# A change to a kernel

A Trainium2 kernel in Tile for eight cores. Each change is traced through the code before it is run; then its result is given, and at the end why.

## The inputs

From the reference program:

~~~python
D_MODEL = 1024
BATCH = 1
SEQ = 256
DEPTH = 2
N_MIXERS = 2
N_HEADS = 8
HEAD_DIM = D_MODEL // N_HEADS
ATTN_WIDTH = N_HEADS * HEAD_DIM
BLOCK = 256
TOPK_BLOCKS = 3
QUERY_CHUNK = 32
CONV_WIDTH = 3
D_FF = int(math.ceil((8 * D_MODEL / 3) / 256) * 256)
N_ATTN_LAYERS = (DEPTH + 1) // 2
N_CONV_LAYERS = DEPTH // 2
EPS = 1e-6
kernel_name = "hybrid_moba_shortconv_adaln"
_drawn_inputs = setup_float32
def setup_float32(seed: int = 0) -> dict:
    key = jax.random.key(0)
    ks = jax.random.split(key, 16)
    f32 = jnp.float32
    nrm = lambda k, shape, s: (jax.random.normal(k, shape, f32) * s)
    return {
        "x": nrm(ks[0], (BATCH, SEQ, D_MODEL), 1.0),
        "c": nrm(ks[1], (BATCH, D_MODEL), 1.0),
        "w_ada": nrm(ks[2], (DEPTH, D_MODEL, 6 * D_MODEL), 0.5 * D_MODEL ** -0.5),
        "b_ada": nrm(ks[3], (DEPTH, 6 * D_MODEL), 0.02),
        "norm_mix": 1.0 + nrm(ks[4], (DEPTH, D_MODEL), 0.02),
        "norm_ffn": 1.0 + nrm(ks[5], (DEPTH, D_MODEL), 0.02),
        "w_qkv": nrm(ks[6], (N_ATTN_LAYERS, D_MODEL, 3 * ATTN_WIDTH), D_MODEL ** -0.5),
        "w_o": nrm(ks[7], (N_ATTN_LAYERS, ATTN_WIDTH, D_MODEL), ATTN_WIDTH ** -0.5),
        "q_gain": 1.0 + nrm(ks[8], (N_ATTN_LAYERS, HEAD_DIM), 0.02),
        "k_gain": 1.0 + nrm(ks[9], (N_ATTN_LAYERS, HEAD_DIM), 0.02),
        "w_in": nrm(ks[10], (N_CONV_LAYERS, D_MODEL, 3 * D_MODEL), D_MODEL ** -0.5),
        "conv_w": nrm(ks[11], (N_CONV_LAYERS, CONV_WIDTH, D_MODEL), CONV_WIDTH ** -0.5),
        "w_out": nrm(ks[12], (N_CONV_LAYERS, D_MODEL, D_MODEL), D_MODEL ** -0.5),
        "w_gate_up": nrm(ks[13], (DEPTH, D_MODEL, 2 * D_FF), D_MODEL ** -0.5),
        "w_down": nrm(ks[14], (DEPTH, D_FF, D_MODEL), D_FF ** -0.5),
    }
def setup_float32(seed=0):
    import zlib
    import numpy as np
    out = dict(_drawn_inputs(seed))
    spreads = {}
    factors = {'norm_mix': 4.619, 'norm_ffn': 6.491, 'q_gain': 8.0, 'k_gain': 8.0}
    for name, (base, spread) in spreads.items():
        noise = np.random.default_rng([zlib.crc32(name.encode()), seed]).standard_normal(out[name].shape)
        drawn = base * np.exp(spread * noise) if base else spread * noise
        out[name] = __import__('jax').numpy.asarray(drawn.astype(out[name].dtype))
    for name, factor in factors.items():
        out[name] = (out[name] * factor).astype(out[name].dtype)
    return out
def setup_inputs():
    return {k: jnp.asarray(v).astype(jnp.bfloat16) for k, v in setup_float32(0).items()}
~~~

## The kernel

This version passes the check below.

~~~python
from concourse import bass, mybir
ALL = ("core_a", "core_b", "hbm")
BF = mybir.dt.bfloat16
F32 = mybir.dt.float32
AF = mybir.ActivationFunctionType
OP = mybir.AluOpType
AX = mybir.AxisListType
EPS = 1e-6
FT = (128, 128, 96)
LNEXP = "natural_log_exp_and_others"
SILU = "silu_and_others"
H = range(2)
def input_shard_spec():
    return {
        "c": (None, ALL),
        "w_ada": (None, ALL, None),
        "w_o": (None, None, ALL),
        "w_out": (None, None, ALL),
        "w_down": (None, ALL, None),
        "conv_w": (None, None, ALL),
    }
def kernel(tc, ins, outs):
    nc = tc.nc
    out = outs[0]
    with (
        tc.sbuf_pool(name="w", bufs=1) as wp,
        tc.sbuf_pool(name="a", bufs=1) as ap,
        tc.sbuf_pool(name="t", bufs=3) as tp,
        tc.sbuf_pool(name="g", bufs=6) as gp,
        tc.psum_pool(name="psA", bufs=4) as psA,
        tc.psum_pool(name="psS", bufs=2) as psS,
        tc.psum_pool(name="psT", bufs=1) as psT,
        tc.psum_pool(name="psW", bufs=1) as psW,
        tc.manual_schedule(),
    ):
        V, S, T, G, Y = nc.vector, nc.scalar, nc.tensor, nc.gpsimd, nc.sync
        def bank():
            return psA.tile([128, 512], F32, name="mm")
        def small():
            return psS.tile([128, 512], F32, name="sm")
        cT = ap.tile([128, 1], BF, name="cT")
        wada = [wp.tile([128, 2048], BF, name=f"wada{i}") for i in range(6)]
        xt = [ap.tile([128, 1024], BF, name=f"xt{h}") for h in H]
        Y.dma_start(out=cT[:], in_=ins["c"].rearrange("o p -> p o"))
        S.dma_start(out=wada[0][:], in_=ins["w_ada"][0, :, 0:2048])
        for h in H:
            Y.dma_start(out=xt[h][:], in_=ins["x"][0, h * 128 : (h + 1) * 128, :])
        epst = ap.tile([128, 1], F32, name="epst")
        V.memset(epst[:], EPS)
        onb = ap.tile([128, 512], BF, name="onb")
        V.memset(onb[:], 1.0)
        onf = ap.tile([128, 128], F32, name="onf")
        V.memset(onf[:], 1.0)
        idf = ap.tile([128, 128], F32, name="idf")
        G.memset(idf[:], 0.0)
        G.affine_select(out=idf[:], in_=idf[:], compare_op=OP.not_equal, fill=1.0, base=0,
                        pattern=[[-1, 128]], channel_multiplier=1)
        negm = ap.tile([128, 128], BF, name="negm")
        G.memset(negm[:], 0.0)
        G.affine_select(out=negm[:], in_=negm[:], compare_op=OP.is_ge, fill=-1e30, base=0,
                        pattern=[[-1, 128]], channel_multiplier=1)
        idb = ap.tile([128, 128], BF, name="idb")
        V.tensor_copy(idb[:], idf[:])
        cu = ap.tile([128, 258], BF, name="cu")
        V.memset(cu[:, 0:2], 0.0)
        vpid = V.partition_id()
        pw = psW.tile([128, 512], F32, name="warm")
        def warm(n):
            for _ in range(n):
                T.matmul(pw[:], lhsT=onb[:, 0:128], rhs=onb[:], start=True, stop=True)
        S.preload_act_table_set(LNEXP)
        prm = ap.tile([128, 128], BF, name="prm")
        prm2 = ap.tile([2, 128], BF, name="prm2")
        prm3 = ap.tile([3, 128], BF, name="prm3")
        Y.dma_start(out=prm[0:96, :], in_=ins["b_ada"].rearrange("l (m f) -> (l m) f", f=128))
        Y.dma_start(out=prm[96:112, :], in_=ins["norm_mix"].rearrange("l (m f) -> (l m) f", f=128))
        Y.dma_start(out=prm[112:128, :], in_=ins["norm_ffn"].rearrange("l (m f) -> (l m) f", f=128))
        e = ap.tile([128, 1], F32, name="e")
        S.activation(e[:], cT[:], AF.Exp, scale=-1.0)
        pid = Y.partition_id()
        wq = [wp.tile([128, 8, 128], BF, name=f"wq{c}") for c in range(3)]
        wo = wp.tile([128, 8, 128], BF, name="wo")
        gu = [[wp.tile([128, 4, 352], BF, name=f"gu{l}_{i}") for i in range(4)] for l in range(2)]
        wd = [[wp.tile([FT[j], 1024], BF, name=f"wd{l}_{j}") for j in range(3)] for l in range(2)]
        win = [wp.tile([128, 8, 128], BF, name=f"win{c}") for c in range(3)]
        wou = wp.tile([128, 8, 128], BF, name="wou")
        flow = []
        def load(dst, src, depth=5, gate=None):
            d = Y.dma_start(out=dst, in_=src)
            sync = mybir.DependencyInfo(mybir.DependencyClass.Sync, mybir.DependencyReason.DATA)
            if len(flow) >= depth:
                tc.add_manual_dep(d.ins, flow[-depth].ins.name, sync, reason="paced load")
            if gate is not None:
                tc.add_manual_dep(d.ins, gate.ins.name, sync, reason="load behind an exchange")
            flow.append(d)
        def load_gu(l, kh, **kw):
            guv = ins["w_gate_up"][l].rearrange("(k p) (c f) -> p k c f", p=128, c=2)
            for c in range(2):
                load(gu[l][c * 2 + kh][:], guv[:, kh * 4 : kh * 4 + 4, c, bass.ds(pid * 352, 352)], **kw)
        def load_wd(l, **kw):
            for j in range(3):
                load(wd[l][j][:], ins["w_down"][l, j * 128 : j * 128 + FT[j], :], **kw)
        def load_cols(dst, src, halves=(0, 1), **kw):
            for kh in halves:
                load(dst[:, kh * 4 : kh * 4 + 4, :], src[:, kh * 4 : kh * 4 + 4, :], **kw)
        def load_ada(i, **kw):
            l, q = divmod(i, 3)
            for p in range(2):
                load(wada[i][:, p * 1024 : p * 1024 + 1024],
                     ins["w_ada"][l, :, q * 2048 + p * 1024 : q * 2048 + p * 1024 + 1024], **kw)
        wqv = ins["w_qkv"][0].rearrange("(k p) (c f) -> p k c f", p=128, c=3)
        wqs = [wqv[:, :, c, bass.ds(pid * 128, 128)] for c in range(3)]
        wiv = ins["w_in"][0].rearrange("(k p) (c f) -> p k c f", p=128, c=3)
        wis = [wiv[:, :, c, bass.ds(pid * 128, 128)] for c in range(3)]
        load_cols(wq[1], wqs[1], (0,))
        ada_b = (0, 16, 48, 64)
        ada_n = (16, 32, 16, 32)
        ada_w = ((0,), (1, 2), (3,), (4, 5))
        ada_s = [ap.tile([128, n], F32, name=f"adas{i}") for i, n in enumerate(ada_n)]
        ada_r = [ap.tile([128, 8, n], F32, name=f"adar{i}") for i, n in enumerate(ada_n)]
        o_s = [ap.tile([128, 128], BF, name=f"o_s{h}") for h in H]
        o_r = [ap.tile([128, 8, 128], BF, name=f"o_r{h}") for h in H]
        xs_s = [[ap.tile([128, 128], BF, name=f"xs_s{i}_{h}") for h in H] for i in range(3)]
        xs_e = [[ap.tile([128, 8, 130], BF, name=f"xs_r{i}_{h}") for h in H] for i in range(3)]
        xs_r = [[t[:, :, 0:128] for t in p] for p in xs_e]
        sq_s = [[ap.tile([1, 128], BF, name=f"sq_s{i}_{h}") for h in H] for i in range(3)]
        sq_r = [[ap.tile([8, 128], BF, name=f"sq_r{i}_{h}") for h in H] for i in range(3)]
        z_s = [ap.tile([128, 128], BF, name=f"z_s{h}") for h in H]
        z_r = [ap.tile([128, 8, 128], BF, name=f"z_r{h}") for h in H]
        pd_s = [[ap.tile([128, 8, 128], BF, name=f"pd_s{i}_{h}") for h in H] for i in range(2)]
        pd_r = [[ap.tile([128, 8, 128], BF, name=f"pd_r{i}_{h}") for h in H] for i in range(2)]
        f_s = [ap.tile([128, 128], BF, name=f"f_s{h}") for h in H]
        f_r = [ap.tile([128, 8, 128], BF, name=f"f_r{h}") for h in H]
        shared = [*ada_r, *o_r, *sum(xs_e, []), *sum(sq_r, []), *z_r, *sum(pd_r, []), *f_r]
        with tc.collective(
            replica_groups=[list(range(8))], shared_outs=[t[:] for t in shared], sems=len(shared)
        ) as cc:
            sems = {id(t): s for t, s in zip(shared, cc.sems)}
            def bcast(tile, src, **kw):
                dst = tile[:, :, 0:128] if tile.shape[-1] == 130 else tile[:]
                sem = sems[id(tile)]
                inc = cc.remote_dma_broadcast_einops(dst, src[:], remote_sem=sem, **kw)
                cc.wait_inc(sem, inc, acquire=[dst])
                return cc.last_trigger
            def gather(tile, src):
                return bcast(tile, src, repeat="R p f -> S p R f")
            def rsq(dst, src):
                n = src.shape[-1]
                ln = tp.tile([128, 256], F32, name="ln")
                S.activation(ln[:, 0:n], src, AF.Ln, bias=epst[:])
                S.activation(dst, ln[:, 0:n], AF.Exp, scale=-0.5)
            V.tensor_scalar(e[:], e[:], 1.0, None, OP.add)
            V.reciprocal(e[:], e[:])
            scf = ap.tile([128, 1], F32, name="scf")
            V.tensor_mul(scf[:], cT[:], e[:])
            sc2 = ap.tile([128, 2], BF, name="sc2")
            V.tensor_copy(sc2[:, 0:1], scf[:])
            V.tensor_tensor(sc2[:, 1:2], scf[:], sc2[:, 0:1], OP.subtract)
            mods = ap.tile([128, 2, 6, 8], F32, name="mods")
            modsv = mods[:].rearrange("p l c k -> p (l c k)")
            prmT = ap.tile([128, 128], F32, name="prmT")
            prm2T = ap.tile([128, 2], F32, name="prm2T")
            prm3T = ap.tile([128, 3], F32, name="prm3T")
            def ada_mm(g):
                n = ada_n[g]
                ps = small()
                pv = ps[:, 0 : 2 * n].rearrange("p (m t) -> p m t", t=2)
                for m in range(n):
                    T.matmul(pv[:, m, :], lhsT=wada[ada_w[g][m // 16]][:, (m % 16) * 128 : (m % 16 + 1) * 128],
                             rhs=sc2[:], start=True, stop=True)
                return pv
            def ada_send(g, pv):
                d = V.tensor_reduce(ada_s[g][:], pv, AX.X, OP.add)
                gather(ada_r[g], ada_s[g])
                return d
            def ada_sum(g):
                V.tensor_reduce(modsv[:, ada_b[g] : ada_b[g] + ada_n[g]], ada_r[g][:].rearrange("p r m -> p m r"), AX.X, OP.add)
            def ada_bias(g):
                sl = modsv[:, ada_b[g] : ada_b[g] + ada_n[g]]
                V.tensor_add(sl, sl, prmT[:, ada_b[g] : ada_b[g] + ada_n[g]])
            def ada_recv(g):
                ada_sum(g)
                ada_bias(g)
            warm(8)
            first = ada_send(0, ada_mm(0))
            load_cols(wq[0], wqs[0], (0,), gate=first)
            for c in (1, 0):
                load_cols(wq[c], wqs[c], (1,))
            Y.dma_start(out=prm2[0:1, :], in_=ins["q_gain"][:, :])
            Y.dma_start(out=prm2[1:2, :], in_=ins["k_gain"][:, :])
            load_cols(wq[2], wqs[2])
            load_ada(1)
            load_ada(2)
            load(wo[:], ins["w_o"][0].rearrange("(p k) f -> p k f", k=8))
            Y.dma_start(out=prm3[:], in_=ins["conv_w"][0])
            load_gu(0, 0)
            guv = ins["w_gate_up"][0].rearrange("(k p) (c f) -> p k c f", p=128, c=2)
            load(gu[0][1][:], guv[:, 4:8, 0, bass.ds(pid * 352, 352)])
            wdv = [ins["w_down"][0, j * 128 : j * 128 + FT[j], :] for j in range(3)]
            for j in (2, 0):
                load(wd[0][j][:], wdv[j])
            load(gu[0][3][:, 0:2, :], guv[:, 4:6, 1, bass.ds(pid * 352, 352)])
            ms = ap.tile([128, 2], F32, name="ms")
            rt = ap.tile([128, 2], F32, name="rt")
            xTt = ap.tile([128, 8, 256], BF, name="xT")
            xT = [xTt[:, k, :] for k in range(8)]
            for h in H:
                px = psA.tile([128, 8, 128], BF, name="mm")
                for k in range(8):
                    T.transpose(px[:, k, :], xt[h][:, k * 128 : (k + 1) * 128], idb[:])
                V.tensor_copy(xTt[:, :, h * 128 : (h + 1) * 128], px[:])
                if h == 0:
                    ada_sum(0)
                junk = tp.tile([128, 1024], BF, name="junk")
                S.activation(junk[:], xt[h][:], AF.Square, scale=1.0 / 32, accum_out=ms[:, h : h + 1])
            pt = psT.tile([128, 1024], BF, name="tp")
            T.transpose(pt[:, 0:128], prm[:], idb[:])
            S.copy(prmT[:], pt[:, 0:128])
            tpid = T.partition_id()
            for h in H:
                T.transpose(pt[:, 256 + h * 128 : 384 + h * 128], xt[h][:, bass.ds(tpid * 128, 128)], idb[:])
            warm(3)
            rsq(rt[:], ms[:])
            ada_bias(0)
            s0 = ap.tile([128, 8], F32, name="s0")
            V.scalar_tensor_tensor(s0[:], mods[:, 0, 1, :], 1.0, prmT[:, 96:104], OP.add, OP.mult)
            shb = ap.tile([128, 8, 2], BF, name="shb")
            V.tensor_copy(shb[:, :, 0], mods[:, 0, 0, :])
            V.tensor_tensor(shb[:, :, 1], mods[:, 0, 0, :], shb[:, :, 0], OP.subtract)
            xh = ap.tile([128, 8, 256], BF, name="xh")
            xl = ap.tile([128, 8, 256], BF, name="xl")
            rb = ap.tile([128, 256], F32, name="rb0")
            gqk = ap.tile([128, 1], F32, name="gqk")
            gown = ap.tile([128, 4], F32, name="gown")
            pb = small()
            pbv = pb[:, 0:6].rearrange("p (c t) -> p c t", t=2)
            bq = ap.tile([128, 3], F32, name="bq")
            bqs = ap.tile([128, 2], F32, name="bqs")
            psq, psk = bank(), bank()
            dgs = [tp.tile([128, 128], F32, name="dg") for _ in H]
            def proj(k, t):
                for c, ps in ((1, psk), (0, psq)):
                    T.matmul(ps[:, 0:256], lhsT=wq[c][:, k, :], rhs=(xh, xl)[t][:, k, :],
                             start=(k == 0 and t == 0), stop=(k == 7 and t == 1))
            for k in range(8):
                S.activation(xh[:, k, :], xT[k], AF.Copy, scale=s0[:, k : k + 1])
                V.scalar_tensor_tensor(xl[:, k, :], xT[k], s0[:, k : k + 1], xh[:, k, :], OP.mult, OP.subtract)
                proj(k, 0)
                if k:
                    proj(k - 1, 1)
                if k == 2:
                    for h in H:
                        V.tensor_scalar(dgs[h][:], idf[:], rt[:, h : h + 1], None, OP.mult)
                if k == 3:
                    V.tensor_copy(
                        gown[:], prmT[:, 96:128].rearrange("p (i k) -> p i k", k=8)[:, :, bass.ds(vpid, 1)].rearrange("p i k -> p (i k)"))
                if k == 4:
                    prb = small()
                    for h in H:
                        T.matmul(prb[:, h * 128 : (h + 1) * 128], lhsT=onf[:], rhs=dgs[h][:], start=True, stop=True)
                if k == 5:
                    for c in range(2):
                        for j in range(8):
                            T.matmul(pbv[:, c, :], lhsT=wq[c][:, j, :], rhs=shb[:, j, :], start=(j == 0), stop=(j == 7))
                    T.transpose(pt[:, 128:130], prm2[:], idb[0:2, 0:2])
            proj(7, 1)
            V.tensor_copy(rb[:], prb[:, 0:256])
            V.tensor_copy(prm2T[:], pt[:, 128:130])
            V.tensor_reduce(bq[:, 0:2], pbv[:, 0:2, :], AX.X, OP.add)
            V.tensor_scalar(gqk[:], prm2T[:, 0:1], prm2T[:, 1:2], 128.0 ** -0.5, OP.mult, OP.mult)
            V.tensor_scalar(bqs[:], bq[:, 0:2], 128.0 ** -0.5, None, OP.mult)
            psv = bank()
            def value(h):
                for k in range(8):
                    T.matmul(psv[:, h * 128 : (h + 1) * 128], lhsT=xh[:, k, h * 128 : (h + 1) * 128],
                             rhs=wq[2][:, k, :], start=(k == 0), stop=(k == 7))
            value(0)
            for k in range(8):
                T.matmul(pbv[:, 2, :], lhsT=wq[2][:, k, :], rhs=shb[:, k, :], start=(k == 0), stop=(k == 7))
            tq = ap.tile([128, 256], F32, name="tq")
            tk = ap.tile([128, 256], F32, name="tk")
            sqk = ap.tile([128, 256], BF, name="sqk")
            sqq = ap.tile([128, 256], BF, name="sqq")
            V.tensor_tensor(tk[:], psk[:, 0:256], rb[:], OP.mult)
            S.activation(sqk[:], tk[:], AF.Square, scale=128.0 ** -0.5, bias=bqs[:, 1:2])
            V.tensor_tensor(tq[:], psq[:, 0:256], rb[:], OP.mult)
            S.activation(sqq[:], tq[:], AF.Square, scale=128.0 ** -0.5, bias=bqs[:, 0:1])
            V.tensor_reduce(bq[:, 2:3], pbv[:, 2:3, :], AX.X, OP.add)
            kn = ap.tile([128, 256], F32, name="kn")
            V.tensor_scalar(kn[:], tk[:], bq[:, 1:2], None, OP.add)
            qf = ap.tile([128, 256], F32, name="qf")
            V.tensor_scalar(qf[:], tq[:], bq[:, 0:1], gqk[:], OP.add, OP.mult)
            xo = [[ap.tile([128, 128], F32, name=f"xo{i}_{h}") for h in H] for i in range(4)]
            for h in H:
                V.tensor_copy(xo[0][h][:], pt[:, 256 + h * 128 : 384 + h * 128])
            pk = small()
            T.matmul(pk[:, 0:256], lhsT=onb[:, 0:128], rhs=sqk[:], start=True, stop=True)
            pq = small()
            for h in H:
                T.matmul(pq[:, h : 1 + h], lhsT=sqq[:, h * 128 : (h + 1) * 128], rhs=onb[:, 0:1], start=True, stop=True)
            ss = []
            for h in H:
                n = 128 * (h + 1)
                s = bank()
                if h:
                    T.matmul(s[:, 0:128], lhsT=qf[:, 128:256], rhs=kn[:, 0:128], start=True, stop=True)
                T.matmul(s[:, n - 128 : n], lhsT=idb[:], rhs=negm[:], start=True, stop=False)
                T.matmul(s[:, n - 128 : n], lhsT=qf[:, h * 128 : (h + 1) * 128], rhs=kn[:, n - 128 : n], start=False, stop=True)
                ss.append(s)
            value(1)
            vt = ap.tile([128, 2, 128], BF, name="vt")
            rk = ap.tile([128, 256], F32, name="rk")
            rq = ap.tile([128, 2], F32, name="rq")
            lnk = ap.tile([128, 258], F32, name="lnk")
            S.activation(lnk[:, 0:256], pk[:, 0:256], AF.Ln, bias=epst[:])
            S.activation(lnk[:, 256:258], pq[:, 0:2], AF.Ln, bias=epst[:])
            S.activation(rk[:], lnk[:, 0:256], AF.Exp, scale=-0.5)
            S.activation(rq[:], lnk[:, 256:258], AF.Exp, scale=-0.5)
            mx = ap.tile([128, 2], F32, name="mx")
            nb = ap.tile([128, 2], F32, name="nb")
            rs = ap.tile([128, 2], F32, name="rs")
            P = ap.tile([128, 2, 256], BF, name="P")
            ada1 = ada_mm(1)
            warm(1)
            sc = ap.tile([128, 2, 256], F32, name="sc")
            for h in H:
                n = 128 * (h + 1)
                V.tensor_tensor_reduce(out=sc[:, h, 0:n], in0=ss[h][:, 0:n], in1=rk[:, 0:n], scale=rq[:, h : h + 1], scalar=-3.0e38,
                                       op0=OP.mult, op1=OP.max, accum_out=mx[:, h : h + 1])
                V.tensor_scalar(nb[:, h : h + 1], mx[:, h : h + 1], -1.0, None, OP.mult)
                S.activation(P[:, h, 0:n], sc[:, h, 0:n], AF.Exp, bias=nb[:, h : h + 1], accum_out=rs[:, h : h + 1])
                S.activation(vt[:, h, :], psv[:, h * 128 : (h + 1) * 128], AF.Copy, scale=rt[:, h : h + 1])
            pT = psT.tile([128, 1024], BF, name="tp")
            PT = [tp.tile([128, 2, 128], BF, name="PT") for _ in H]
            def p_norm(h):
                n = 128 * (h + 1)
                V.tensor_scalar(P[:, h, 0:n], P[:, h, 0:n], rs[:, h : h + 1], None, OP.mult)
            def p_flip(h):
                for j in range(h + 1):
                    T.transpose(pT[:, (h + j) * 128 : (h + j + 1) * 128], P[:, h, j * 128 : (j + 1) * 128], idb[:])
                V.tensor_copy(PT[h][:, 0 : h + 1, :], pT[:, h * 128 : h * 128 + 128 * (h + 1)].rearrange("p (i t) -> p i t", t=128))
            def p_out(h):
                po = bank()
                for j in range(h + 1):
                    T.matmul(po[:, 0:128], lhsT=vt[:, j, :], rhs=PT[h][:, j, :], start=(j == 0), stop=(j == h))
                d = S.activation(o_s[h][:], po[:, 0:128], AF.Identity, bias=bq[:, 2:3])
                bcast(o_r[h], o_s[h], repeat="R (a k) f -> S (R a) k f", sizes={"k": 8})
                return d
            V.reciprocal(rs[:, 0:1], rs[:, 0:1])
            p_norm(0)
            ada_send(1, ada1)
            V.reciprocal(rs[:, 1:2], rs[:, 1:2])
            p_flip(0)
            p_norm(1)
            p_out(0)
            p_flip(1)
            o_done = p_out(1)
            wav = [ins["w_ada"][1, :, p * 1024 : p * 1024 + 1024] for p in range(2)]
            load(gu[0][3][:, 2:4, :], guv[:, 6:8, 1, bass.ds(pid * 352, 352)], gate=o_done)
            own = ap.tile([128, 12], F32, name="own")
            so = ap.tile([128, 3], F32, name="so")
            gs = ap.tile([128, 3], F32, name="gs")
            xsc = [[ap.tile([128, 128], F32, name=f"xsc{i}_{h}") for h in H] for i in range(3)]
            def own_mods(l, lo, hi):
                V.tensor_copy(own[:, l * 6 + lo : l * 6 + hi], mods[:, l, lo:hi, bass.ds(vpid, 1)].rearrange("p c k -> p (c k)"))
            def norm_prep(i, l, csh, gcol, gate):
                V.scalar_tensor_tensor(so[:, i : i + 1], own[:, l * 6 + csh + 1 : l * 6 + csh + 2], 1.0,
                                       gown[:, gcol : gcol + 1], OP.add, OP.mult)
                V.tensor_tensor(gs[:, i : i + 1], so[:, i : i + 1], own[:, gate : gate + 1], OP.mult)
                V.tensor_copy(xs_e[i][0][:, :, 128], mods[:, l, csh, :])
            def prescale(i, h):
                V.tensor_scalar(xsc[i][h][:], xo[i][h][:], so[:, i : i + 1], None, OP.mult)
            def update(i, h, ps, gate):
                sent = V.scalar_tensor_tensor(xs_s[i][h][:], ps, gs[:, i : i + 1], xsc[i][h][:], OP.mult, OP.add)
                gather(xs_e[i][h], xs_s[i][h])
                V.scalar_tensor_tensor(xo[i + 1][h][:], ps, own[:, gate : gate + 1], xo[i][h][:], OP.mult, OP.add)
                return sent
            def rows(i, h):
                sq = tp.tile([128, 128], BF, name="sq")
                S.activation(sq[:], xo[i + 1][h][:], AF.Square, scale=1.0 / 32)
                p1 = small()
                T.matmul(p1[0:1, 0:128], lhsT=onb[:, 0:1], rhs=sq[:], start=True, stop=True)
                d = S.copy(sq_s[i][h][:], p1[0:1, 0:128])
                bcast(sq_r[i][h], sq_s[i][h], repeat="R p f -> S (R p) f")
                return d
            def norm_recv(i, h):
                ps = small()
                T.matmul(ps[:, 0:128], lhsT=onb[0:8, 0:128], rhs=sq_r[i][h][:], start=True, stop=True)
                r = ap.tile([128, 1, 128], F32, name=f"rb{i}_{h}")
                rsq(r[:, 0, :], ps[:, 0:128])
                return r
            def two(r, m=128):
                return r[0:m].to_broadcast([m, 2, 128])
            def colpar(xr, w):
                ps = bank()
                for k in range(8):
                    T.matmul(ps[:, 0:128], lhsT=w[:, k, :], rhs=xr[:, k, :], start=(k == 0), stop=(k == 7))
                return ps[:, 0:128]
            def pair(ps, n, m=128):
                return ps[0:m, 0 : 2 * n].rearrange("p (c t) -> p c t", c=2)
            class Ffn:
                def __init__(self, i, l):
                    self.i, self.l = i, l
                    self.b = ap.tile([128, 3, 2], F32, name=f"bias{i}")
                    self.f = [ap.tile([128, 3, 128], BF, name=f"f{l}_{h}") for h in H]
                    self.r, self.ps, self.t, self.n, self.g, self.pd = {}, {}, {}, {}, {}, {}
                def full(self, h, j, norm=None):
                    n = 129 - h
                    ps = self.ps[h, j] = bank()
                    for c in range(2):
                        for k in range(8):
                            T.matmul(ps[0 : FT[j], c * n : (c + 1) * n],
                                     lhsT=gu[self.l][c * 2 + k // 4][:, k % 4, j * 128 : j * 128 + FT[j]],
                                     rhs=xs_e[self.i][h][:, k, 0:n], start=(k == 0), stop=(k == 7))
                        if c == 0 and norm is not None:
                            self.r[norm] = norm_recv(self.i, norm)
                def scaled(self, h, j):
                    m = FT[j]
                    pv = pair(self.ps[h, j], 129 - h, m)
                    if h == 0:
                        V.tensor_copy(self.b[0:m, j, :], pv[:, :, 128])
                    t = self.t[h, j] = gp.tile([128, 2, 128], F32, name="tg")
                    V.tensor_tensor(t[0:m], pv[:, :, 0:128], two(self.r[h], m), OP.mult)
                def gate_product(self, h, j):
                    m, t = FT[j], self.t[h, j]
                    u = gp.tile([128, 128], F32, name="gu")
                    V.tensor_scalar(u[0:m], t[0:m, 1, :], self.b[0:m, j, 1:2], None, OP.add)
                    n = self.n[h, j] = gp.tile([128, 128], F32, name="gn")
                    V.scalar_tensor_tensor(n[0:m], t[0:m, 0, :], self.b[0:m, j, 0:1], u[0:m], OP.add, OP.mult)
                def sig(self, h, j, step):
                    m = FT[j]
                    if step == 0:
                        g = self.g[h, j] = gp.tile([128, 128], F32, name="sg")
                        S.activation(g[0:m], self.t[h, j][0:m, 0, :], AF.Exp, scale=-1.0, bias=self.nb[0:m, j : j + 1])
                    else:
                        g = self.g[h, j]
                        S.activation(g[0:m], g[0:m], (None, AF.Ln, AF.Exp)[step], **(dict(bias=onf[0:m, 0:1]), dict(scale=-1.0))[step - 1])
                def neg(self, j):
                    if j == 0:
                        self.nb = ap.tile([128, 3], F32, name=f"nbias{self.i}")
                    V.tensor_scalar(self.nb[0 : FT[j], j : j + 1], self.b[0 : FT[j], j, 0:1], -1.0, None, OP.mult)
                def finish(self, h, j):
                    m = FT[j]
                    V.tensor_tensor(self.f[h][0:m, j, :], self.n[h, j][0:m], self.g[h, j][0:m], OP.mult)
                def silu(self, h, j):
                    m = FT[j]
                    g = self.g[h, j] = gp.tile([128, 128], F32, name="sg")
                    S.activation(g[0:m], self.t[h, j][0:m, 0, :], AF.Silu, bias=self.b[0:m, j, 0:1])
                def prod(self, h, j):
                    m = FT[j]
                    V.scalar_tensor_tensor(self.f[h][0:m, j, :], self.t[h, j][0:m, 1, :], self.b[0:m, j, 1:2], self.g[h, j][0:m],
                                           OP.add, OP.mult)
                def down(self, h, js):
                    for d0, n in ((0, 4), (4, 2), (6, 2)):
                        if 0 in js:
                            self.pd[h, d0] = bank()
                        ps = self.pd[h, d0]
                        for s in range(n):
                            for j in js:
                                T.matmul(ps[:, s * 128 : (s + 1) * 128], lhsT=wd[self.l][j][:, (d0 + s) * 128 : (d0 + s + 1) * 128],
                                         rhs=self.f[h][0 : FT[j], j, :], start=(j == 0 and s == 0), stop=(j == 2),
                                         skip_group_check=True)
                def ship(self, h, d0):
                    n = 4 if d0 == 0 else 2
                    pv = self.pd[h, d0][:, 0 : n * 128].rearrange("p (s t) -> p s t", s=n)
                    eng = V.tensor_copy if d0 == 4 else S.copy
                    self.sent = eng(pd_s[self.l][h][:, d0 : d0 + n, :], pv)
                    if d0 == 6:
                        bcast(pd_r[self.l][h], pd_s[self.l][h], rearrange="R p S f -> S p R f")
                def first(self, mid=lambda: None, ada=lambda: None):
                    self.full(0, 0, norm=0)
                    self.scaled(0, 0)
                    self.neg(0)
                    self.sig(0, 0, 0)
                    self.gate_product(0, 0)
                    self.sig(0, 0, 1)
                    mid()
                    self.full(0, 1)
                    self.scaled(0, 1)
                    self.neg(1)
                    self.sig(0, 1, 0)
                    self.sig(0, 0, 2)
                    self.gate_product(0, 1)
                    self.sig(0, 1, 1)
                    self.finish(0, 0)
                    self.full(0, 2)
                    self.sig(0, 1, 2)
                    self.scaled(0, 2)
                    self.neg(2)
                    self.sig(0, 2, 0)
                    ada()
                    self.finish(0, 1)
                    self.gate_product(0, 2)
                    self.sig(0, 2, 1)
                    self.sig(0, 2, 2)
                def down_first(self):
                    self.down(0, (0, 1, 2))
                    self.ship(0, 0)
                    self.ship(0, 4)
                    self.ship(0, 6)
                def down_second(self, part):
                    self.down(1, ((0, 1), (2,))[part])
            dj = [ap.tile([128, 128], BF, name=f"dj{j}") for j in range(3)]
            ada_recv(1)
            own_mods(0, 0, 6)
            norm_prep(0, 0, 3, 2, 2)
            for h in H:
                prescale(0, h)
            warm(3)
            update(0, 0, colpar(o_r[0], wo), 2)
            cB = colpar(o_r[1], wo)
            row = rows(0, 0)
            sent = update(0, 1, cB, 2)
            rows(0, 1)
            load(wada[3][:, 0:1024], wav[0], gate=row)
            load(wada[3][:, 1024:2048], wav[1])
            load(wd[0][1][:], wdv[1])
            for c in (1, 2):
                load_cols(win[c], wis[c])
            load_ada(4)
            load_ada(5)
            wouv = ins["w_out"][0].rearrange("(p k) f -> p k f", k=8)
            def ada_2():
                ada_send(2, ada_mm(2))
                p3 = psT.tile([128, 1024], BF, name="tp")
                T.transpose(p3[:, 0:3], prm3[:], idb[0:3, 0:3])
                V.tensor_copy(prm3T[:], p3[:, 0:3])
            def down_sum(h):
                ps = bank()
                for r in range(8):
                    T.matmul(ps[:, 0:128], lhsT=idb[:], rhs=pd_r[0][h][:, r, :], start=(r == 0), stop=(r == 7))
                return ps[:, 0:128]
            F0 = Ffn(0, 0)
            F0.first(ada=ada_2)
            F0.full(1, 0, norm=1)
            F0.finish(0, 2)
            F0.scaled(1, 0)
            F0.sig(1, 0, 0)
            F0.gate_product(1, 0)
            F0.sig(1, 0, 1)
            F0.down_first()
            load_cols(win[0], wis[0], gate=F0.sent)
            ada_recv(2)
            F0.sig(1, 0, 2)
            own_mods(1, 0, 2)
            norm_prep(1, 1, 0, 1, 5)
            prescale(1, 0)
            F0.full(1, 1)
            F0.finish(1, 0)
            F0.scaled(1, 1)
            F0.sig(1, 1, 0)
            F0.gate_product(1, 1)
            F0.sig(1, 1, 1)
            F0.sig(1, 1, 2)
            F0.full(1, 2)
            F0.finish(1, 1)
            sumA = down_sum(0)
            F0.scaled(1, 2)
            F0.sig(1, 2, 0)
            sent = update(1, 0, sumA, 5)
            load(wou[:], wouv, gate=sent)
            F0.sig(1, 2, 1)
            F0.gate_product(1, 2)
            F0.sig(1, 2, 2)
            F0.down_second(0)
            row = rows(1, 0)
            F0.finish(1, 2)
            F0.down_second(1)
            for d0 in (0, 4, 6):
                F0.ship(1, d0)
            guw = ins["w_gate_up"][1].rearrange("(k p) (c f) -> p k c f", p=128, c=2)
            def load_g1(i, p, gate=None):
                k = (i % 2) * 4 + p * 2
                load(gu[1][i][:, p * 2 : p * 2 + 2, :], guw[:, k : k + 2, i // 2, bass.ds(pid * 352, 352)], gate=gate)
            load_g1(0, 0)
            load_g1(0, 1)
            load_g1(2, 0)
            load_g1(2, 1)
            for j in range(3):
                V.tensor_scalar(dj[j][:], idf[:], prm3T[:, j : j + 1], None, OP.mult)
            bb = ap.tile([128, 3], F32, name="bb")
            tcu = [tp.tile([128, 2, 128], F32, name="tcu") for _ in H]
            t_u = [tp.tile([128, 128], F32, name="t_u") for _ in H]
            t_b = [tp.tile([128, 128], F32, name="t_b") for _ in H]
            pc, pcb, rbs = {}, {}, {}
            def conv_in(h, cols, norm=None):
                ps, n = bank(), 129 - h
                for i, c in enumerate(cols):
                    for k in range(8):
                        T.matmul(ps[:, i * n : (i + 1) * n], lhsT=win[c][:, k, :], rhs=xs_e[1][h][:, k, 0:n],
                                 start=(k == 0), stop=(k == 7))
                    if i == 0 and norm is not None:
                        rbs[norm] = norm_recv(1, norm)
                return ps
            def conv_mul(h):
                n = 129 - h
                if h == 0:
                    V.tensor_copy(bb[:, 1:3], pair(pc[h], n)[:, :, 128])
                V.tensor_tensor(tcu[h][:], pair(pc[h], n)[:, :, 0:128], two(rbs[h]), OP.mult)
                V.tensor_scalar(t_u[h][:], tcu[h][:, 1, :], bb[:, 2:3], None, OP.add)
            def conv_gate(h):
                o0 = h * 128
                V.scalar_tensor_tensor(cu[:, 2 + o0 : 130 + o0], tcu[h][:, 0, :], bb[:, 1:2], t_u[h][:], OP.add, OP.mult)
            def conv_b(h):
                if h == 0:
                    V.tensor_copy(bb[:, 0:1], pcb[h][:, 128:129])
                V.tensor_tensor(t_b[h][:], pcb[h][:, 0:128], rbs[h][:, 0, :], OP.mult)
            def conv_out(h):
                o0 = h * 128
                py = small()
                for j in range(3):
                    T.matmul(py[:, 0:128], lhsT=dj[j][:], rhs=cu[:, j + o0 : j + 128 + o0], start=(j == 0), stop=(j == 2))
                d = V.scalar_tensor_tensor(z_s[h][:], t_b[h][:], bb[:, 0:1], py[:, 0:128], OP.add, OP.mult)
                bcast(z_r[h], z_s[h], repeat="R (a k) f -> S (R a) k f", sizes={"k": 8})
                return d
            pc[0] = conv_in(0, (1, 2), norm=0)
            conv_mul(0)
            pcb[0] = conv_in(0, (0,))
            conv_gate(0)
            ada3 = ada_mm(3)
            conv_b(0)
            ada_send(3, ada3)
            prescale(1, 1)
            d = conv_out(0)
            load_g1(1, 0, gate=d)
            load_g1(1, 1)
            sumB = down_sum(1)
            update(1, 1, sumB, 5)
            ada_recv(3)
            rows(1, 1)
            own_mods(1, 2, 6)
            norm_prep(2, 1, 3, 3, 8)
            prescale(2, 0)
            warm(2)
            sent = update(2, 0, colpar(z_r[0], wou), 8)
            load_g1(3, 0, gate=sent)
            load_g1(3, 1)
            load_wd(1)
            pc[1] = conv_in(1, (1, 2), norm=1)
            conv_mul(1)
            pcb[1] = conv_in(1, (0,))
            conv_gate(1)
            rows(2, 0)
            conv_b(1)
            conv_out(1)
            prescale(2, 1)
            dgg = ap.tile([128, 128], BF, name="dgg")
            V.tensor_scalar(dgg[:], idf[:], own[:, 11:12], None, OP.mult)
            F1 = Ffn(2, 1)
            def out_second():
                update(2, 1, colpar(z_r[1], wou), 8)
            def rows_second():
                rows(2, 1)
            F1.first(out_second, rows_second)
            F1.full(1, 0, norm=1)
            S.preload_act_table_set(SILU)
            F1.finish(0, 2)
            F1.scaled(1, 0)
            F1.silu(1, 0)
            F1.down_first()
            F1.prod(1, 0)
            F1.full(1, 1)
            F1.scaled(1, 1)
            F1.silu(1, 1)
            F1.prod(1, 1)
            F1.full(1, 2)
            F1.scaled(1, 2)
            F1.silu(1, 2)
            F1.prod(1, 2)
            F1.down_second(0)
            F1.down_second(1)
            for d0 in (0, 4, 6):
                F1.ship(1, d0)
            pf = []
            for h in H:
                pf.append(bank())
                T.matmul(pf[h][:, 0:128], lhsT=xo[3][h][:], rhs=idf[:], start=True, stop=False)
            warm(2)
            for h in H:
                for r in range(8):
                    T.matmul(pf[h][:, 0:128], lhsT=pd_r[1][h][:, r, :], rhs=dgg[:], start=False, stop=(r == 7))
                V.tensor_copy(f_s[h][:], pf[h][:, 0:128])
                gather(f_r[h], f_s[h])
                Y.dma_start(out=out[0, h * 128 : (h + 1) * 128, :], in_=f_r[h][:].rearrange("p r f -> p (r f)"))
~~~

## The check

Each version is built for the chip and then run in the instruction-level simulator with its race detector on. The run must end, and the outputs must be finite and agree with the reference within bounds. A version can fail by a data race, a semaphore race, a deadlock, NaN or inf, wrong values, a read of memory that it has not written, or a refusal by the build. The simulator fills memory that was never written with NaN and refuses most reads of bytes that still belong to an earlier tile. Tile gives a tile its slot at its first write; tiles of one tag take their slots in the order in which the code first writes them, while other ready work may be reordered; a deadlock over slots is found when the kernel is built.

## Change 1, to the kernel above

~~~diff
--- before.py
+++ after.py
@@ -483,7 +483,7 @@
                     self.gate_product(0, 1)
                     self.sig(0, 1, 1)
                     self.finish(0, 0)
-                    self.full(0, 2)
+                    self.full(0, 2, norm=1)
                     self.sig(0, 1, 2)
                     self.scaled(0, 2)
                     self.neg(2)
@@ -518,7 +518,7 @@
             for c in (1, 2):
                 load_cols(win[c], wis[c])
             load_ada(4)
-            load_ada(5)
+            load(wada[5][:, 0:1024], ins["w_ada"][1, :, 4096:5120])
             wouv = ins["w_out"][0].rearrange("(p k) f -> p k f", k=8)
             def ada_2():
                 ada_send(2, ada_mm(2))
@@ -532,42 +532,44 @@
                 return ps[:, 0:128]
             F0 = Ffn(0, 0)
             F0.first(ada=ada_2)
-            F0.full(1, 0, norm=1)
+            F0.full(1, 0)
+            F0.scaled(1, 0)
             F0.finish(0, 2)
-            F0.scaled(1, 0)
             F0.sig(1, 0, 0)
             F0.gate_product(1, 0)
             F0.sig(1, 0, 1)
+            F0.full(1, 1)
+            ada_recv(2)
+            own_mods(1, 0, 2)
+            F0.scaled(1, 1)
+            F0.sig(1, 0, 2)
+            F0.sig(1, 1, 0)
+            norm_prep(1, 1, 0, 1, 5)
+            F0.gate_product(1, 1)
             F0.down_first()
             load_cols(win[0], wis[0], gate=F0.sent)
-            ada_recv(2)
-            F0.sig(1, 0, 2)
-            own_mods(1, 0, 2)
-            norm_prep(1, 1, 0, 1, 5)
-            prescale(1, 0)
-            F0.full(1, 1)
-            F0.finish(1, 0)
-            F0.scaled(1, 1)
-            F0.sig(1, 1, 0)
-            F0.gate_product(1, 1)
             F0.sig(1, 1, 1)
             F0.sig(1, 1, 2)
+            F0.finish(1, 0)
+            prescale(1, 0)
             F0.full(1, 2)
             F0.finish(1, 1)
-            sumA = down_sum(0)
             F0.scaled(1, 2)
             F0.sig(1, 2, 0)
+            F0.down_second(0)
+            sumA = down_sum(0)
+            F0.gate_product(1, 2)
+            F0.sig(1, 2, 1)
+            F0.sig(1, 2, 2)
             sent = update(1, 0, sumA, 5)
-            load(wou[:], wouv, gate=sent)
-            F0.sig(1, 2, 1)
-            F0.gate_product(1, 2)
-            F0.sig(1, 2, 2)
-            F0.down_second(0)
-            row = rows(1, 0)
             F0.finish(1, 2)
             F0.down_second(1)
+            row = rows(1, 0)
+            load(wada[5][:, 1024:2048], ins["w_ada"][1, :, 5120:6144], gate=row)
+            load(wou[:], wouv)
             for d0 in (0, 4, 6):
                 F0.ship(1, d0)
+            warm(3)
             guw = ins["w_gate_up"][1].rearrange("(k p) (c f) -> p k c f", p=128, c=2)
             def load_g1(i, p, gate=None):
                 k = (i % 2) * 4 + p * 2
@@ -620,8 +622,8 @@
             ada3 = ada_mm(3)
             conv_b(0)
             ada_send(3, ada3)
+            d = conv_out(0)
             prescale(1, 1)
-            d = conv_out(0)
             load_g1(1, 0, gate=d)
             load_g1(1, 1)
             sumB = down_sum(1)
@@ -652,7 +654,7 @@
             def rows_second():
                 rows(2, 1)
             F1.first(out_second, rows_second)
-            F1.full(1, 0, norm=1)
+            F1.full(1, 0)
             S.preload_act_table_set(SILU)
             F1.finish(0, 2)
             F1.scaled(1, 0)
~~~

### Trace

1. Hunks in order.
 - `Ffn.first`: `self.full(0, 2)` gains `norm=1`. This traces `norm_recv(self.i, 1)` there, touching a `sm` bank, an `ln` tile, `sq_r[i][1]` and `r[1]`.
 - `load_ada(5)` becomes its first half; the second half loads later, gated on `row`.
 - The F0 block is reordered: `full(1, 0)` without norm, `full(1, 1)` and `ada_recv(2)` before `down_first`, `down_second(0)` before `sumA`, `rows(1, 0)` after `down_second(1)`, plus `warm(3)`.
 - `conv_out(0)` and `prescale(1, 1)` swap.
 - After `F1.first`, `F1.full(1, 0)` loses `norm=1`.

2. Does F0 have what its moved `norm_recv(0, 1)` reads? It reads `rhs=sq_r[i][h][:]`, that is `sq_r[0][1]`. `rows(0, 1)` is traced before `F0 = Ffn(0, 0)`, and its `bcast` includes `cc.wait_inc(sem, inc, acquire=[dst])`. The name `r[1]` is set in `full(0, 2)`, before `scaled(1, 0)` uses it. Closed for F0.

3. `sm` has two slots. The order in F0 is `norm_recv(0,0)`, `norm_recv(0,1)`, `ada_mm(2)`, then `rows(1,0)`. The first two are drained by `S.activation(ln...)` and the third by `V.tensor_reduce(ada_s[g]...)`, each traced before the slot is needed again. No cycle.

4. Do four `mm` banks suffice in F0? `full` takes one each for (0,0), (0,1), (0,2), (1,0), (1,1), each drained by its `scaled`. `down_first` takes three, drained by three `ship` calls. `full(1, 2)` takes one, drained by `scaled(1, 2)`. `down_second(0)` then holds three and `down_sum(0)` takes the fourth, drained by `update(1, 0, sumA, 5)`. `down_second(1)` only adds j=2 to the three held banks. Four at most, so it fits.

5. Operand readiness in F0: `down_first` needs `f[0]` j=0,1,2; `finish(0, 2)` now follows `scaled(1, 0)` but precedes it. `down_second(0)` needs `finish(1, 0)` and `finish(1, 1)`; both are traced earlier, after steps 0, 1 and 2 of their `sig`. `finish(1, 2)` precedes `down_second(1)`. The `gp` tags have six slots and F0 makes six tiles of each, so no slot is reused within F0.

6. `ada_recv(2)` moves up, but `ada_send(2, ...)` was already traced through `ada=ada_2`. `norm_prep(1, ...)` precedes `prescale(1, 0)` and `update(1, 0, ...)`. Both halves of `wada[5]` are loaded before `ada_mm(3)` in program order; `row` is assigned before its use as a gate and does not depend on that load. `wou` is loaded before `colpar(z_r[0], wou)`. The swap with `prescale(1, 1)` touches separate tiles.

7. `first` is a method of the class, so F1 also runs the added norm. Who fills `sq_r[2][1]` there? The call is `F1.first(out_second, rows_second)`, and `rows_second` is `rows(2, 1)`, passed as `ada`. The order inside `first` is `full(0,0,norm=0)`, ..., `mid()`, `full(0,1)`, ..., `full(0, 2, norm=1)`, `sig(0,1,2)`, `scaled(0,2)`, `neg(2)`, `sig(0,2,0)`, `ada()`. The read therefore comes before `ada()`.

8. Within F1's `full(0, 2, norm=1)`, after the eight matmuls of c=0, TensorE issues `T.matmul(ps[:, 0:128], lhsT=onb[0:8, 0:128], rhs=sq_r[i][h][:], ...)` with i=2, h=1. The only writer of that tile is `bcast(sq_r[i][h], sq_s[i][h], ...)` in `rows(2, 1)`, and its `wait_inc` is traced after this read. No earlier `wait_inc` acquires the tile for a dependency to follow; the later one can only be ordered behind the local read.

9. Could the remote bytes arrive early anyway? On each core `rows(2, 1)` begins with `S.activation(sq[:], xo[i + 1][h][:], AF.Square...)`, behind `sig(0, 2, 0)` on ScalarE, whose queue the Trainium skill's PSUM material calls strict FIFO. `sig(0, 2, 0)` reads what `scaled(0, 2)` wrote, and that waits for `full(0, 2)`, whose matmuls start and complete in program order. So a core sends its row only after its own premature read. A peer's arrival is not ordered against this core's read either, but the row this core sends itself always comes too late.

10. The tile is named `sq_r2_1` in a `bufs=1` pool, so no earlier tile of that name put finite data there. The matmul reads unwritten bytes; Ln and Exp would carry NaN into `r[1]`, then `scaled(1, 0)`. F1's old place for the norm, `full(1, 0, norm=1)`, lay after `rows_second`; the last hunk removes it.

11. Forecast: F0's reorder holds, but F1 reads `sq_r[2][1]` before any write to it on every schedule. The unwritten read is met first; NaN downstream and a race with peers' writes are its consequences or companions. Failure as a read of never-written memory is expected.

Verdict before the run: it reads memory that it has not written, or goes out of bounds (chance of passing: 3 in 100).

### Result

The version read memory that it had not written, or went out of bounds.

~~~text
concourse.bass_interp.WorkerFailure: Worker process crashed during simulation: 1 (exit code 1), 2 (exit code 1), 3 (exit code 1), 4 (exit code 1), 5 (exit code 1), 6 (exit code 1), 7 (exit code 1), 8 (exit code 1)
Worker 1 raised RuntimeError: Attempt to read data for sbuf tensor sq_r2_1_225 (id: 83) accessed memory that's uninitialized
(The other workers' errors are in this exception's `raised`, and on stderr.)
~~~

## Trying a fix

Steps 7 to 10 found this fault: sbuf tensor sq_r2_1_225 (id: 83), reported by worker 1, is sq_r[2][1], and all eight workers crashed. The repair keeps the early norm where self.l is 0 and gives F1 its norm in full(1, 0), after rows(2, 1).

~~~diff
--- before.py
+++ after.py
@@ -484,5 +484,5 @@
                     self.sig(0, 1, 1)
                     self.finish(0, 0)
-                    self.full(0, 2, norm=1)
+                    self.full(0, 2, norm=1 if self.l == 0 else None)
                     self.sig(0, 1, 2)
                     self.scaled(0, 2)
@@ -655,5 +655,5 @@
                 rows(2, 1)
             F1.first(out_second, rows_second)
-            F1.full(1, 0)
+            F1.full(1, 0, norm=1)
             S.preload_act_table_set(SILU)
             F1.finish(0, 2)
~~~

F1 now reads sq_r[2][1] only after rows(2, 1) has traced its broadcast and wait_inc, and r[1] is still set before scaled(1, 0). F0 keeps its reordered block, whose banks peak at four of four mm slots with three held by down_second(0) and one by down_sum(0). No tile is added. The remaining risk is a fault elsewhere in that reorder which the crash hid; the recount finds none. Chance of passing: 91 in 100.

The patched version passed the check.

The patch cures the fault: in the run F1's norm follows `rows(2, 1)`, and the version, not run on a chip, passed. F0 keeps its early norm and new order, and the other hunks stay. Given up is the early norm in F1, which returns to its old place. Moving `ada()` ahead of `self.full(0, 2, norm=1)` is another place to mend, untried. The hunks were tested only together.

## Why change 1 failed

The deciding rule is a settled fact of the tools' source: of this core's accesses to the acquired buffer, `cc.wait_inc` holds only the later ones, so a read traced before it does not wait for the arrivals. Before the change, the norm stood in `F1.full(1, 0, norm=1)`, traced after `rows_second`.

A chip, not run, would be harmed: the row sum would take stale bytes for at least the core's own row, giving a wrong `r[1]` for the second half of the tokens.

The trace in hindsight. Steps 7 to 10 decided it, and step 9's queue argument makes it certain on every core; the strict FIFO rule that it rests on is in the Trainium skill's PSUM page. Step 11 overstates when it says that F1 reads the tile before any write to it on every schedule: as step 9 says, a peer that runs ahead may land its row first, and only the core's own row is certain to be missing.

The clean close of F0 in steps 2 to 6 is borne out by the patched version, which keeps F0's new order and passed. The NaN downstream in steps 10 and 11 was not reached, since the read itself was refused. The unordered arrival of peers' rows was not reported by the failing run; the patched version does not have it, because there the read follows `rows_second` and waits on the acquired count.

To carry over. When a receive moves inside a method shared by two instances, place each instance's callbacks in the order and check that the broadcast filling the buffer and its `wait_inc` are traced before the read, since `wait_inc` does not hold earlier accesses.
